# A change to a kernel

A Trainium2 kernel in Tile for eight cores. Each change is traced through the code before it is run; then its result is given, and at the end why.

## The inputs

From the reference program:

~~~python
D_MODEL = 1024
BATCH = 1
SEQ = 128
DEPTH = 2
DEC_BATCH = 1
DEC_SEQ = 512
PAST_LEN = 128
GRID_W = 64
SC_WIDTH = D_MODEL // 2
SC_KERNEL = 3
N_HEADS = 8
QK_DIM = 64
V_DIM = 2 * QK_DIM
ATTN_WIDTH = N_HEADS * V_DIM
CF_WIDTH = D_MODEL // 2
CF_KERNEL = 31
D_FF = 4 * D_MODEL
N_BRANCH = 3
Q_BLOCK = 128
ROPE_BASE = 10000.0
EPS = 1e-6
IN_SIZES = (SC_WIDTH, SC_WIDTH, SC_WIDTH,
            N_HEADS * 2 * QK_DIM, N_HEADS * 2 * QK_DIM, ATTN_WIDTH,
            2 * CF_WIDTH, D_MODEL, D_MODEL, D_MODEL)
IN_COLS = 3 * SC_WIDTH + 2 * N_HEADS * 2 * QK_DIM + ATTN_WIDTH + 2 * CF_WIDTH + N_BRANCH * D_MODEL
kernel_name = "hybrid_diff_flow_gated_branches_step"
_drawn_inputs = setup_float32
def setup_float32(seed: int = 0) -> dict:
    key = jax.random.key(0)
    ks = jax.random.split(key, 40)
    def nrm(i, shape, scale):
        return jax.random.normal(ks[i], shape, jnp.float32) * scale
    def gain(i, shape):
        return 1.0 + 0.05 * jax.random.normal(ks[i], shape, jnp.float32)
    D, L = D_MODEL, DEPTH
    return {
        "x_prompt": nrm(0, (BATCH, SEQ, D), 1.0),
        "x_sample": nrm(1, (DEC_BATCH, DEC_SEQ, D), 1.0),
        "cache_k": nrm(2, (DEC_BATCH, L, PAST_LEN, N_HEADS, 2, QK_DIM), 1.0),
        "cache_v": nrm(3, (DEC_BATCH, L, PAST_LEN, N_HEADS, V_DIM), 1.0),
        "c": nrm(4, (DEC_BATCH, D), 1.0),
        "c_ctx": nrm(5, (D,), 1.0),
        "w_mod": nrm(6, (L, D, 6 * D), 0.5 * D ** -0.5),
        "b_mod": nrm(7, (L, 6 * D), 0.02),
        "g_pre_mix": gain(8, (L, D)),
        "g_post_mix": gain(9, (L, D)),
        "g_pre_mlp": gain(10, (L, D)),
        "g_post_mlp": gain(11, (L, D)),
        "w_in": nrm(12, (L, D, IN_COLS), D ** -0.5),
        "sc_conv_w": nrm(13, (L, SC_KERNEL, SC_WIDTH), SC_KERNEL ** -0.5),
        "sc_w_out": nrm(14, (L, SC_WIDTH, D), SC_WIDTH ** -0.5),
        "lam_q1": nrm(15, (L, QK_DIM), 0.1),
        "lam_k1": nrm(16, (L, QK_DIM), 0.1),
        "lam_q2": nrm(17, (L, QK_DIM), 0.1),
        "lam_k2": nrm(18, (L, QK_DIM), 0.1),
        "subln_g": gain(19, (L, V_DIM)),
        "attn_w_out": nrm(20, (L, ATTN_WIDTH, D), ATTN_WIDTH ** -0.5),
        "cf_conv_w": nrm(21, (L, CF_KERNEL, CF_WIDTH), CF_KERNEL ** -0.5),
        "cf_conv_b": nrm(22, (L, CF_WIDTH), 0.02),
        "cf_ln_g": gain(23, (L, CF_WIDTH)),
        "cf_ln_b": nrm(24, (L, CF_WIDTH), 0.02),
        "cf_w_out": nrm(25, (L, CF_WIDTH, D), CF_WIDTH ** -0.5),
        "cf_b_out": nrm(26, (L, D), 0.02),
        "w_o": nrm(27, (L, D, D), D ** -0.5),
        "w_ff1": nrm(28, (L, D, D_FF), D ** -0.5),
        "w_ff2": nrm(29, (L, D_FF, D), D_FF ** -0.5),
    }
def setup_float32(seed=0):
    import zlib
    import numpy as np
    out = dict(_drawn_inputs(seed))
    spreads = {}
    factors = {'g_post_mlp': 3.016,
     'lam_q1': 7.766,
     'lam_k1': 8.0,
     'lam_q2': 26.003,
     'lam_k2': 6.938,
     'subln_g': 24.623,
     'cf_conv_b': 8.0,
     'cf_ln_g': 27.529,
     'cf_ln_b': 64.0,
     'cf_b_out': 47.271,
     'g_post_mix': 2.789}
    for name, (base, spread) in spreads.items():
        noise = np.random.default_rng([zlib.crc32(name.encode()), seed]).standard_normal(out[name].shape)
        drawn = base * np.exp(spread * noise) if base else spread * noise
        out[name] = __import__('jax').numpy.asarray(drawn.astype(out[name].dtype))
    for name, factor in factors.items():
        out[name] = (out[name] * factor).astype(out[name].dtype)
    return out
def setup_inputs():
    return {k: jnp.asarray(v).astype(jnp.bfloat16) for k, v in setup_float32(0).items()}
~~~

## The kernel

This version passes the check below. Parts that the changes do not touch are left out, as marked.

~~~python
import contextlib
import math
import ml_dtypes
import numpy as np
import concourse.bass as bass
from concourse import mybir
BF = mybir.dt.bfloat16
F32 = mybir.dt.float32
ACT = mybir.ActivationFunctionType
ALU = mybir.AluOpType
AX = mybir.AxisListType
ENG = mybir.EngineType
GROUPS = [list(range(8))]
EPS = 1e-6
def input_shard_spec():
    return {}
def _tables():
    pos = np.arange(512)
    row, col = pos // 64, pos % 64
    inv = 10000.0 ** (-np.arange(16, dtype=np.float64) / 16)
    cos = np.zeros((128, 512), np.float32)
    sin = np.zeros((128, 512), np.float32)
# ... lines 23 to 34 left out
def kernel(tc, ins, outs):
    with contextlib.ExitStack() as ctx:
        _body(tc, ins, outs, ctx)
def _body(tc, ins, outs, ctx):
# ... lines 39 to 44 left out
    ap_ = ctx.enter_context(tc.sbuf_pool(name="acts", bufs=1))
# ... lines 46 to 49 left out
    def bank(b, name, dtype=F32):
        return pP.tile([128, 512 if dtype == F32 else 1024], dtype, name=name, tag=f"b{b}{dtype}", offset=2048 * b)
    def bank2(b, name):
        return pP.tile([128, 1024], F32, name=name, tag=f"bb{b}", offset=2048 * b)
    turn = {"f": 0, "n": 0}
    def psF(name, dtype=F32):
        if turn["n"] == 1:
            return bank(6, name, dtype)
        ring = (6, 7) if turn["n"] == 0 else (6, 0, 1, 2)
        turn["f"] = (turn["f"] + 1) % len(ring)
        return bank(ring[turn["f"]], name, dtype)
    def pair(b, name):
        return [bank(b, name), bank(b + 1, name)]
    def mm(out, lhsT, rhs, start, stop):
        return nc.tensor.matmul(out, lhsT=lhsT, rhs=rhs, start=start, stop=stop)
    def half(t, h):
        return t[h][:, 0:320].rearrange("p (d t) -> p d t", t=80)
    def after(dma, inst):
        tc.add_manual_dep(dma.ins, inst.ins.name, mybir.DependencyInfo(mybir.DependencyClass.Sync, mybir.DependencyReason.DATA), reason="pace the loads")
    cst = cp.tile([128, 1472], BF, name="cst")
# ... lines 70 to 72 left out
    vec = cp.tile([80, 128], BF, name="vec")
# ... lines 74 to 76 left out
    xo = ap_.tile([80, 1024], BF, name="xo")
    nc.sync.dma_start(out=xo[0:64, :], in_=ins["x_sample"][0][bass.ds(pid * 64, 64), :])
    nc.sync.dma_start(out=xo[64:80, :], in_=ins["x_prompt"][0][bass.ds(pid * 16, 16), :])
    wmA = wp_.tile([128, 8, 256], BF, name="wmA", tag="wattn")
    nc.sync.dma_start(out=wmA[:], in_=wm[0].rearrange("(k p) c -> p k c", p=128)[:, :, bass.ds(pid * 256, 256)])
    bm = cp.tile([96, 128], BF, name="bm")
# ... lines 83 to 85 left out
    lamv = cp.tile([1, 4, 128], BF, name="lamv")
    for i, n in enumerate(("lam_q1", "lam_k1", "lam_q2", "lam_k2")):
        g.dma_start(out=lamv[0:1, i, :], in_=ins[n].rearrange("(a l) d -> a (l d)", a=1))
    W = {}
    def kp(w):
        return w.rearrange("(k p) c -> p k c", p=128)
    def small_loads():
        for c0 in (0, 64):
            nc.sync.dma_start(out=sv[0:62, c0:c0 + 64], in_=ins["cf_conv_w"].rearrange("l t c -> (l t) c")[:, bass.ds(pid * 64, 64)])
            nc.sync.dma_start(out=sv[62:68, c0:c0 + 64], in_=ins["sc_conv_w"].rearrange("l t c -> (l t) c")[:, bass.ds(pid * 64, 64)])
            nc.sync.dma_start(out=sv[68:70, c0:c0 + 64], in_=ins["cf_conv_b"][:, bass.ds(pid * 64, 64)])
            nc.sync.dma_start(out=sv[70:86, c0:c0 + 64], in_=ins["cf_ln_g"].rearrange("l (r c) -> (l r) c", c=64))
            nc.sync.dma_start(out=sv[86:102, c0:c0 + 64], in_=ins["cf_ln_b"].rearrange("l (r c) -> (l r) c", c=64))
        nc.sync.dma_start(out=sv[102:104, :], in_=ins["subln_g"][:, :])
        nc.sync.dma_start(out=cfb[0:1, :, :], in_=ins["cf_b_out"].rearrange("(a l) d -> a l d", a=1))
        nc.sync.dma_start(out=cst[:, 448:1472], in_=table[:, 448:1472])
    def load_win(l, between=None):
        wi = kp(ins["w_in"][l])
        qkv = wp_.tile([128, 8, 3, 128], BF, name="wqkv")
# ... lines 105 to 109 left out
        ct = wp_.tile([128, 8, 5, 64], BF, name="wct")
        for slot, off in ((3, 1024), (4, 5120), (1, 512), (2, 4608), (0, 0)):
            r.append(nc.sync.dma_start(out=ct[:, :, slot, :], in_=wi[:, :, bass.ds(pid * 64 + off, 64)]))
        gt = wp_.tile([128, 8, 384], BF, name="wgt")
# ... lines 114 to 117 left out
    def load_cache(l):
        ck = wp_.tile([128, 128], BF, name="ck")
        r = [nc.sync.dma_start(out=ck[:], in_=ins["cache_k"][0, l].rearrange("t h c d -> t (h c d)")[:, bass.ds(pid * 128, 128)])]
        vall = wp_.tile([128, 5, 128], BF, name="vall")
        r.append(nc.sync.dma_start(out=vall[:, 0, :], in_=ins["cache_v"][0, l].rearrange("t h e -> t (h e)")[:, bass.ds(pid * 128, 128)]))
        W["ck"], W["vall"] = ck, vall
        return r
    def load_mid(l):
        aw = wp_.tile([128, 8, 1024], BF, name="wattn")
        sc = wp_.tile([128, 4, 1024], BF, name="wsc")
        cf = wp_.tile([128, 4, 1024], BF, name="wcf")
        wo = wp_.tile([128, 8, 1024], BF, name="wo")
        r = [nc.sync.dma_start(out=aw[:], in_=kp(ins["attn_w_out"][l])),
             nc.sync.dma_start(out=sc[:], in_=kp(ins["sc_w_out"][l])),
             nc.sync.dma_start(out=cf[:], in_=kp(ins["cf_w_out"][l])),
             nc.sync.dma_start(out=wo[:], in_=kp(ins["w_o"][l]))]
        W["aw"], W["sc"], W["cf"], W["wo"] = aw, sc, cf, wo
        return r
    def load_ff(l):
        f1 = wp_.tile([128, 8, 512], BF, name="wff1")
        f2 = wp_.tile([128, 4, 1024], BF, name="wff2")
        r = [nc.sync.dma_start(out=f1[:], in_=kp(ins["w_ff1"][l])[:, :, bass.ds(pid * 512, 512)]),
             nc.sync.dma_start(out=f2[:], in_=kp(ins["w_ff2"][l][bass.ds(pid * 512, 512), :]))]
        W["f1"], W["f2"] = f1, f2
        return r
    def const(name, shape, val, dt=F32):
        t = cp.tile(shape, dt, name=name)
        v.memset(t[:], val)
        return t
# ... lines 147 to 151 left out
    mhalf = const("mhalf", [128, 2], -0.5)
    ones32 = const("ones32", [128, 128], 1.0)
    warm_src = const("warm_src", [128, 512], 0.0, BF)
    cfs = cp.tile([128, 544], BF, name="cfs")
    cfp = cp.tile([128, 160], BF, name="cfp")
    scs = cp.tile([128, 516], BF, name="scs")
    scp = cp.tile([128, 132], BF, name="scp")
    sv = cp.tile([104, 128], BF, name="sv")
    cfb = cp.tile([128, 2, 1024], BF, name="cfb")
    for t in (cfs, cfp, scs, scp, sv, cfb):
        v.memset(t[:], 0.0)
    def warm(n, cols=512):
        t = bank(0, "warm")
        for _ in range(n):
            mm(t[:, 0:cols], ones[:], warm_src[:, 0:cols], True, True)
    dum = sp.tile([128, 1], F32, name="dum")
# ... lines 168 to 170 left out
    cv = cp.tile([128, 16], F32, name="cv")
    v.tensor_copy(cv[:], pv[:, 0:16])
    cth = cp.tile([128, 16], F32, name="cth")
    s.activation(cth[:], cv[:], ACT.Tanh, scale=0.5)
    cT = cp.tile([128, 2, 8], BF, name="cT")
    csil = cp.tile([128, 16], F32, name="csil")
    v.scalar_tensor_tensor(csil[:], cth[:], 1.0, cv[:], ALU.add, ALU.mult)
    v.tensor_scalar(cT[:].rearrange("p a k -> p (a k)"), csil[:], 0.5, None, ALU.mult)
    def mod_mm(pm, w, t, t_out):
        for k in range(8):
            mm(pm[:, t_out * 2:t_out * 2 + 2], w[:, k, t * 128:t * 128 + 128], cT[:, :, k], k == 0, k == 7)
    def send(stream, ops, kind):
        res = []
        with tc.collective(replica_groups=GROUPS, shared_outs=[o for o, _, _ in ops], sems=len(ops), stream=stream) as cc:
            incs = []
            for i, (o, a, pat) in enumerate(ops):
                incs.append(cc.remote_dma_broadcast_einops(o, a, remote_sem=cc.sems[i], **{kind: pat}))
            for i, (o, a, pat) in enumerate(ops):
                res.append(cc.wait_inc(cc.sems[i], incs[i], acquire=[o]))
        return res
    xres = ap_.tile([128, 8, 80], F32, name="xres")
    for hf in range(2):
# ... lines 193 to 198 left out
    vT = cp.tile([128, 80], F32, name="vT")
# ... lines 200 to 203 left out
    mownA = ap_.tile([128, 4], F32, name="mownA")
# ... lines 205 to 207 left out
    bT = cp.tile([128, 2, 48], F32, name="bT")
    v.tensor_copy(bT[:].rearrange("p l k -> p (l k)"), pb[:, 0:96])
    mallA = ap_.tile([128, 8, 4], F32, name="mallA")
    send("m", [(mallA[:], mownA[:], "R p f -> S p R f")], "repeat")
    sqt = ap_.tile([128, 8, 80], BF, name="sqt")
    def stat_mm(pr, k0, k1):
        for k in range(k0, k1):
            mm(pr[0:80, 0:1], sqt[:, k, :], n1024[:], k == 0, k == 7)
    def rstd_a(pr, eps):
        va = sp.tile([80, 1], F32, name="va")
        v.tensor_scalar(va[:], pr[0:80, 0:1], eps, None, ALU.add)
        return va
    def rstd_b(pr, va):
        rs = sp.tile([80, 1], BF, name="rs")
        g.tensor_tensor(rs[:], va[:], mhalf[0:80, 0:1], ALU.pow)
        mm(pr[:, 128:208], rs[:].broadcast_to([80, 128]), ident[0:80, 0:80], True, True)
        rb = sp.tile([128, 80], BF, name="rb")
        s.activation(rb[:], pr[:, 128:208], ACT.Copy)
        return rb
    def bc(rb):
        return rb[:].unsqueeze(1).broadcast_to([128, 4, 80])
    def post_norm_add(pt, gain, eps, ready=None, out=None):
        pg = ap_.tile([128, 8, 80], BF, name="pg", tag="mt")
        pr = psF("pr")
# ... lines 232 to 237 left out
        for h in range(2):
            hs = slice(h * 4, h * 4 + 4)
            if h == 1:
                va = rstd_a(pr, eps)
                warm(2)
            v.tensor_tensor(pg[:, hs], half(pt, h), gain[:, hs], ALU.mult)
        rb = rstd_b(pr, va)
        warm(3)
        for h in range(2):
            hs = slice(h * 4, h * 4 + 4)
            v.tensor_tensor(pg[:, hs], pg[:, hs], bc(rb), ALU.mult)
        for h in range(2):
            hs = slice(h * 4, h * 4 + 4)
            v.tensor_tensor((xres if out is None else out)[:, hs], xres[:, hs], pg[:, hs], ALU.add)
    def pre_norm(S, H):
        pr = psF("pr2")
        xS = ap_.tile([128, 8, 80], BF, name="xS")
        for h in range(2):
            hs = slice(h * 4, h * 4 + 4)
            s.activation(sqt[:, hs], xres[:, hs], ACT.Square)
            stat_mm(pr, h * 4, h * 4 + 4)
        rb = None
        if S is not None:
            for h in range(2):
                hs = slice(h * 4, h * 4 + 4)
                v.tensor_tensor(xS[:, hs], xres[:, hs], S[:, hs], ALU.mult)
        va = rstd_a(pr, EPS)
        if S is not None:
            warm(2)
        rb = rstd_b(pr, va)
        if S is not None:
            warm(6)
        return rb, xS
    def pre_out(rb, xS, H):
        out = []
        for h in range(2):
            hs = slice(h * 4, h * 4 + 4)
            ho = ap_.tile([128, 4, 80], BF, name="hown", tag=f"hown{h}")
            v.tensor_tensor(xS[:, hs], xS[:, hs], bc(rb), ALU.mult)
            i = v.tensor_tensor(ho[:], xS[:, hs], H[:, hs], ALU.add)
            out += [ho[:, 0:2, :], ho[:, 2:4, :]]
        return out, i
    pre = {}
    def prep_sums():
        xb = ap_.tile([128, 8, 80], BF, name="xbf")
        sx = ap_.tile([128, 8, 80], BF, name="sxs", tag="xt")
        v.tensor_copy(xb[:], xres[:])
        s.activation(sx[:], xres[:], ACT.Square)
        pre["xb"], pre["sx"] = xb, sx
    def prep_mm(b):
        pr = bank(b, "prA")
        for k in range(8):
            mm(pr[0:80, 0:1], pre["sx"][:, k, :], n1024[:], k == 0, k == 7)
        ac = pre["ac"] = ap_.tile([80, 1], F32, name="ac")
        v.tensor_scalar(ac[:], pr[0:80, 0:1], EPS, None, ALU.add)
    def prep_fin(S):
        xs = ap_.tile([128, 8, 80], BF, name="xs2", tag="xS")
        v.tensor_tensor(xs[:], pre["xb"][:], S[:], ALU.mult)
        pre["xs"] = xs
    def fuse(key, G, S, dep):
        R = cp.tile([128, 8, 3], BF, name=f"fr{key}")
        after(g.memset(R[:, :, 0:1], 1.0 / 1024), dep)
        sq = cp.tile([128, 8, 2], F32, name=f"fq{key}")
        after(g.tensor_tensor(sq[:], G, G, ALU.mult), dep)
        after(g.tensor_scalar(R[:, :, 1:3], sq[:], 1.0 / 1024, None, ALU.mult), dep)
        U = cp.tile([128, 8, 2], BF, name=f"fu{key}")
        after(g.tensor_scalar(U[:], G, 1.0 / 512, None, ALU.mult), dep)
        GS = cp.tile([128, 8, 2], F32, name=f"fg{key}")
        after(g.tensor_tensor(GS[:], G, S, ALU.mult), dep)
        t = ap_.tile([128, 8, 80], BF, name="gs", tag="on")
# ... lines 308 to 310 left out
    def double_norm(pt, gain, H, ready=None):
        xb, xs, ac = pre["xb"], pre["xs"], pre["ac"]
        R, U, GS = pre["fuse"]
        ps_ = ap_.tile([128, 8, 80], BF, name="ps_", tag="xt")
        u = ap_.tile([128, 8, 80], BF, name="u", tag="vTs")
        pr, prb = bank(6, "pr"), bank(7, "prb")
        hs = [slice(0, 4), slice(4, 8)]
        for h in range(2):
            if ready is not None:
                ready(h)
            s.activation(sqt[:, hs[h]], half(pt, h), ACT.Square)
            for k in range(h * 4, h * 4 + 4):
                mm(pr[0:80, 0:3], sqt[:, k, :], R[:, k, :], k == 0, k == 7)
            v.tensor_tensor(u[:, hs[h]], half(pt, h), xb[:, hs[h]], ALU.mult)
        for k in range(8):
            mm(prb[0:80, 0:2], u[:, k, :], U[:, k, :], k == 0, k == 7)
        va = rstd_a(pr, EPS)
        sq = sp.tile([80, 1], F32, name="sq")
        kinds = ((slice(0, 64), 0), (slice(64, 80), 1))
        for rows, c in kinds:
            v.tensor_copy(sq[rows, :], pr[rows, 1 + c:2 + c])
        rs = sp.tile([80, 1], F32, name="rsf")
        g.tensor_tensor(rs[:], va[:], mhalf[0:80, 0:1], ALU.pow)
        rsb = sp.tile([80, 1], BF, name="rs")
        g.tensor_copy(rsb[:], rs[:])
        v.tensor_tensor(ps_[:, hs[0]], half(pt, 0), GS[:, hs[0]], ALU.mult)
        mm(pr[:, 128:208], rsb[:].broadcast_to([80, 128]), ident[0:80, 0:80], True, True)
        rb = sp.tile([128, 80], BF, name="rb")
        s.activation(rb[:], pr[:, 128:208], ACT.Copy)
        t1 = sp.tile([80, 1], F32, name="t1")
        for rows, c in kinds:
            v.scalar_tensor_tensor(t1[rows, :], sq[rows, :], rs[rows, :], prb[rows, c:c + 1], ALU.mult, ALU.add)
        v.scalar_tensor_tensor(t1[:], t1[:], rs[:], ac[:], ALU.mult, ALU.add)
        v.tensor_scalar(t1[:], t1[:], EPS, None, ALU.max)
        rs2 = sp.tile([80, 1], BF, name="rs2")
        g.tensor_tensor(rs2[:], t1[:], mhalf[0:80, 0:1], ALU.pow)
        v.tensor_tensor(ps_[:, hs[1]], half(pt, 1), GS[:, hs[1]], ALU.mult)
        warm(2)
        mm(prb[:, 128:208], rs2[:].broadcast_to([80, 128]), ident[0:80, 0:80], True, True)
        rb2 = sp.tile([128, 80], BF, name="rb2")
        s.activation(rb2[:], prb[:, 128:208], ACT.Copy)
        warm(6)
        out = []
        v.tensor_tensor(ps_[:, hs[0]], ps_[:, hs[0]], bc(rb), ALU.mult)
        for h in range(2):
            v.tensor_tensor(ps_[:, hs[h]], ps_[:, hs[h]], xs[:, hs[h]], ALU.add)
            if h == 0:
                v.tensor_tensor(ps_[:, hs[1]], ps_[:, hs[1]], bc(rb), ALU.mult)
            ho = ap_.tile([128, 4, 80], BF, name="hown", tag=f"hown{h}")
            v.tensor_tensor(ps_[:, hs[h]], ps_[:, hs[h]], bc(rb2), ALU.mult)
            v.tensor_tensor(ho[:], ps_[:, hs[h]], H[:, hs[h]], ALU.add)
            out += [ho[:, 0:2, :], ho[:, 2:4, :]]
        pre["upd"] = (pt, gain, rb)
        return out
    def update_x():
        pt, gain, rb = pre["upd"]
        pg = ap_.tile([128, 8, 80], BF, name="pg", tag="mt")
        for h in range(2):
            v.tensor_tensor(pg[:, h * 4:h * 4 + 4], half(pt, h), gain[:, h * 4:h * 4 + 4], ALU.mult)
        v.tensor_tensor(pg[:], pg[:], rb[:].unsqueeze(1).broadcast_to([128, 8, 80]), ALU.mult)
        return v.tensor_tensor(xres[:], xres[:], pg[:], ALU.add)
    def gather_h(hown, tag):
        hh = [ap_.tile([128, 2, 8, 2, 80], BF, name=f"{tag}{i}") for i in range(2)]
        send("h", [(hh[i // 2][:, i % 2], hown[i], "R p k j -> S p R k j") for i in range(4)], "repeat")
        return lambda k: hh[k // 4][:, (k % 4) // 2, :, k % 2, :]
    rb0, xS0 = pre_norm(None, None)
    MOD = [cp.tile([128, 48, 2], F32, name=f"mod{l}") for l in range(2)]
    DER = [cp.tile([128, 4, 8, 2], F32, name=f"der{l}") for l in range(2)]
    def bias_mod(eng, l, a, b, src):
        eng.tensor_tensor(MOD[l][:, a:b, :].rearrange("p (r t) c -> p r t c", r=8), src,
                          bT[:, l, a:b].rearrange("p (r t) -> p r t", r=8).unsqueeze(3).broadcast_to([128, 8, (b - a) // 8, 2]), ALU.add)
    def derive(eng, l, i):
        b, add = ((1, 1.0), (2, 0.0), (4, 1.0), (5, 0.0))[i]
        gv = vT[:, 16 + i * 16 + l * 8:16 + i * 16 + l * 8 + 8].unsqueeze(2).broadcast_to([128, 8, 2])
        eng.scalar_tensor_tensor(DER[l][:, i, :, :], MOD[l][:, b * 8:b * 8 + 8, :], add, gv, ALU.add, ALU.mult)
    EXP = {}
    def expand(eng, l, n, dep=None):
        m, d = MOD[l], DER[l]
        src = {"S1": d[:, 0], "G1": d[:, 1], "S2": d[:, 2], "G2": d[:, 3], "H1": m[:, 0:8], "H2": m[:, 24:32]}[n]
        t = ap_.tile([128, 8, 80], BF, name=f"x{n}", tag=f"x{n}")
        for j0, j1, c in ((0, 64, 0), (64, 80, 1)):
            o, a = t[:, :, j0:j1], src[:, :, c:c + 1].broadcast_to([128, 8, j1 - j0])
            i = eng.tensor_copy(o, a)
            if dep is not None:
                after(i, dep)
        EXP[n] = t
    bias_mod(v, 0, 0, 16, mallA[:].rearrange("p r (t c) -> p r t c", c=2))
    derive(v, 0, 0)
    expand(v, 0, "S1")
    expand(g, 0, "H1")
    for h in range(2):
        hs = slice(h * 4, h * 4 + 4)
# ... lines 403 to 412 left out
    for i, (pool, tag) in enumerate(((ap_, "h20"), (ap_, "h21"), (wp_, "kva0"), (wp_, "kva1"), (wp_, "wmx"))):
        t = pool.tile([128, 8, 256], BF, name=f"wmB{i}", tag=tag)
        off = pid * 512 + 2048 + i * 256 if i < 2 else pid * 768 + (i - 2) * 256
        after(nc.sync.dma_start(out=t[:], in_=kp(wm[0 if i < 2 else 1])[:, :, bass.ds(off, 256)]), hown_i)
        wmB.append(t)
    mid_loads = load_mid(0)
    CW, SW, LNG, LNB, SUBG, CVB = [], [], [], [], [], []
    nlam = cp.tile([128, 2], F32, name="nlam")
    svT = cp.tile([128, 104], F32, name="svT")
    def setup_layer(l, dep=None):
        def dp(i):
            if dep is not None:
                after(i, dep)
        wpt = cp.tile([128, 32], BF, name=f"wpt{l}")
# ... lines 427 to 429 left out
        cw = cp.tile([128, 32, 64], BF, name=f"cw{l}")
        dp(g.tensor_tensor(cw[:], ident2.unsqueeze(1).broadcast_to([128, 32, 64]), wpt[:].unsqueeze(2).broadcast_to([128, 32, 64]), ALU.mult))
        CW.append(cw)
        sw = cp.tile([128, 2, 2, 64], BF, name=f"sw{l}")
# ... lines 434 to 439 left out
        lg = cp.tile([128, 2, 8], F32, name=f"lg{l}")
# ... lines 441 to 444 left out
        sg = cp.tile([128, 1], F32, name=f"sg{l}")
        dp(g.tensor_scalar(sg[:], svT[:, 102 + l:103 + l], 1.0 - (0.8 - 0.6 * math.exp(-0.3 * l)), None, ALU.mult))
        SUBG.append(sg)
    def setup_lam():
        lpr = cp.tile([1, 2, 2, 64], F32, name="lpr")
        for i in range(2):
            v.tensor_tensor(lpr[0:1, i].rearrange("p l d -> p (l d)"), lamv[0:1, 2 * i, :], lamv[0:1, 2 * i + 1, :], ALU.mult)
        lsm = cp.tile([1, 4], F32, name="lsm")
        v.tensor_reduce(lsm[:], lpr[:].rearrange("p i l d -> p (i l) d"), AX.X, ALU.add)
        lex = cp.tile([1, 4], F32, name="lex")
        s.activation(lex[:], lsm[:], ACT.Exp)
        lng_ = cp.tile([1, 2], F32, name="lneg")
        v.tensor_tensor(lng_[:], lex[0:1, 2:4], lex[0:1, 0:2], ALU.subtract)
        for l in range(2):
            v.tensor_scalar(lng_[0:1, l:l + 1], lng_[0:1, l:l + 1], -(0.8 - 0.6 * math.exp(-0.3 * l)), None, ALU.add)
        pl = psF("pl")
        mm(pl[:, 0:2], ones32[0:1, :], lng_[:], True, True)
        v.tensor_copy(nlam[:], pl[:, 0:2])
    def setup_vectors():
        pv2 = psF("pv3", BF)
        nc.tensor.transpose(pv2[:, 0:104], sv[:], ident[0:104, 0:104])
        v.tensor_copy(svT[:], pv2[:, 0:104])
    prep_sums()
    kvout = [ap_.tile([128, 2, 128], BF, name=f"kvout{l}") for l in range(2)]
    kva = [None, None]
    for l in range(2):
        qkv, ct, gt, vall, ck = W["qkv"], W["ct"], W["gt"], W["vall"], W["ck"]
        sndY = ap_.tile([128, 8, 80], BF, name="sndY")
        sndO = ap_.tile([128, 8, 80], BF, name="sndO")
        sndG = [ap_.tile([128, 8, 80], BF, name=f"sndG{i}") for i in range(3)]
        rcvY = ap_.tile([128, 8, 80], BF, name="rcvY")
        rcvO = ap_.tile([128, 8, 80], BF, name="rcvO")
        rcvG = [ap_.tile([128, 8, 80], BF, name=f"rcvG{i}") for i in range(3)]
        def pmm(dst, lhs, k, smp):
            j0, j1 = (0, 64) if smp else (64, 80)
            return mm(dst.rearrange("p (r j) -> p r j", r=8), lhs, hh(k)[:, :, j0:j1], k == 0, k == 7)
        pq = [pair(2 * j, n) for j, n in enumerate(("pq", "pk", "pvv"))]
        def qkv_part(j, k0, k1):
            for k in range(k0, k1):
                i = pmm(pq[j][0][:, 0:512], qkv[:, k, j, :], k, True)
            for k in range(k0, k1):
                pmm(pq[j][1][:, 0:128], qkv[:, k, j, :], k, False)
            return i
        for j in range(3):
            qkv_part(j, 0, 2)
        qT = ap_.tile([128, 640], BF, name="qT")
        kT = ap_.tile([128, 768], BF, name="kT")
        raw = [ap_.tile([128, 512], BF, name=f"raw{j}") for j in range(2)]
        rdst = ((qT, 0, 512, 0.125), (kT, 128, 640, 1.0))
        def rope_a(j):
            dst, so, po, sc = rdst[j]
            s.activation(raw[j][:], pq[j][0][:, 0:512], ACT.Copy, scale=sc)
            s.activation(dst[:, po:po + 128], pq[j][1][:, 0:128], ACT.Copy, scale=sc)
        def rope_b(j):
            dst, so, po, sc = rdst[j]
            pw = psF("pw")
            mm(pw[:, 0:512], perm, raw[j][:], True, True)
            t1 = ap_.tile([128, 512], BF, name="rt1")
            t2 = ap_.tile([128, 512], BF, name="rt2")
            v.tensor_tensor(t1[:], raw[j][:], cosT, ALU.mult)
            v.tensor_tensor(t2[:], pw[:, 0:512], sinT, ALU.mult)
            v.tensor_tensor(dst[:, so:so + 512], t1[:], t2[:], ALU.add)
        if l == 0:
            setup_lam()
        prep_mm(7)
        last_qkv = qkv_part(0, 2, 8)
        rope_a(0)
        qkv_part(1, 2, 8)
        rope_a(1)
        rope_b(0)
        qkv_part(2, 2, 8)
        if l == 0:
            setup_vectors()
            setup_layer(0)
        vT_ = ap_.tile([128, 640], BF, name="vTs", tag="vTs")
        s.activation(vT_[:, 0:512], pq[2][0][:, 0:512], ACT.Copy)
        s.activation(vT_[:, 512:640], pq[2][1][:, 0:128], ACT.Copy)
        rope_b(1)
        if l == 1:
            mid_loads = load_mid(1)
            for d in mid_loads[:3]:
                after(d, last_qkv)
            for n in ("G1", "S2", "H2", "G2"):
                expand(g, 1, n, last_qkv)
        xt = ap_.tile([128, 640], BF, name="xt", tag="xt")
        bgs = ap_.tile([128, 8, 40], BF, name="bgs")
        def fill_gen():
            w4 = lambda k: ct[:, k, 3:5, :].rearrange("p a c -> p (a c)")
            w2 = lambda k: ct[:, k, 1:3, :].rearrange("p a c -> p (a c)")
            for (smp, a, b, fs, sc_) in ((True, 0, 512, cfs, scs), (False, 512, 640, cfp, scp)):
                n = b - a
                step = 2 if smp else 8
                pt = psF("pxz")
                for k in range(8):
                    pmm(pt[:, 0:n], w4(k), k, smp)
                    if k % step == step - 1 and k < 7:
                        yield
                s.activation(xt[64:128, a:b], pt[64:128, 0:n], ACT.Tanh, scale=0.5)
                s.activation(xt[0:64, a:b], pt[0:64, 0:n], ACT.Copy)
                yield
                pt1 = psF("pca") if smp or not turn["n"] else bank(5, "pca")
                for k in range(8):
                    pmm(pt1[:, 0:n], w2(k), k, smp)
                    if k % step == step - 1 and k < 7:
                        yield
                v.scalar_tensor_tensor(fs[64:128, 15:15 + n], xt[64:128, a:b], 1.0, pt1[64:128, 0:n], ALU.add, ALU.mult)
                v.tensor_tensor(sc_[0:64, 1:1 + n], xt[0:64, a:b], pt1[0:64, 0:n], ALU.mult)
                v.tensor_copy(fs[0:64, 14:14 + n], fs[64:128, 15:15 + n])
                g.tensor_copy(sc_[64:128, 0:n], sc_[0:64, 1:1 + n])
                yield
            pb_ = psF("pbg")
            for k in range(8):
                for b in range(2):
                    mm(pb_[b * 64:b * 64 + 64, 0:320].rearrange("p (r j) -> p r j", r=8), ct[:, k, 0, :],
                       hh(k).rearrange("p r (j two) -> p r j two", two=2)[:, :, :, 1 - b], k == 0, k == 7)
                if k % 2 == 1 and k < 7:
                    yield
            s.activation(bgs[:].rearrange("p r j -> p (r j)"), pb_[:, 0:320], ACT.Copy)
            yield
            pcv = psF("pcv")
            cw = CW[l][:].rearrange("p (i par) m -> p i (par m)", par=2)
            for i in range(16):
                mm(pcv[:, 0:256], cw[:, i, :], cfs[:, 2 * i:2 * i + 512].rearrange("p (n two) -> p n two", two=2)[:, :, 0], i == 0, i == 15)
                if i % 4 == 3:
                    yield
            for i in range(16):
                mm(pcv[:, 256:320], cw[:, i, :], cfp[:, 2 * i:2 * i + 128].rearrange("p (n two) -> p n two", two=2)[:, :, 0], i == 0, i == 15)
            s.activation(sndY[:, :, 0:32], pcv[:, 0:256].rearrange("p (r j) -> p r j", r=8), ACT.Identity, bias=CVB[l])
            s.activation(sndY[:, :, 32:40], pcv[:, 256:320].rearrange("p (r j) -> p r j", r=8), ACT.Identity, bias=CVB[l])
            psc = bank(5, "psc")
            for (a, b, t) in ((0, 256, scs), (256, 320, scp)):
                n = b - a
# ... lines 577 to 580 left out
            if l == 1:
                after(mid_loads[3], i)
            state["y"] = send("y", [(rcvY[:], sndY[:], "R p S j -> S p R j")], "rearrange")
            yield
            if l == 0:
                pm = psF("pmB")
                for t in range(10):
                    mod_mm(pm, wmB[t // 2], t % 2, t)
                    if t % 2 == 1:
                        yield
                mownB = ap_.tile([128, 20], F32, name="mownB")
                after(mid_loads[3], v.tensor_copy(mownB[:], pm[:, 0:20]))
                mallB = ap_.tile([128, 8, 20], F32, name="mallB")
                send("m", [(mallB[:], mownB[:], "R p f -> S p R f")], "repeat")
                state["mallB"] = mallB
                yield
                yield
                yield
            if l == 0:
                bias_mod(v, 0, 16, 48, state["mallB"][:, :, 0:8].rearrange("p r (t c) -> p r t c", c=2))
                bias_mod(v, 1, 0, 48, state["mallB"][:, :, 8:20].rearrange("p r (t c) -> p r t c", c=2))
                for i in range(1, 4):
                    derive(v, 0, i)
                for i in range(4):
                    derive(v, 1, i)
            for t in (1, 0, 2):
                for hf in range(2):
                    pg = psF("pg")
                    for k in range(8):
                        mm(pg[:, 0:320].rearrange("p (r j) -> p r j", j=80), gt[:, k, t * 128:t * 128 + 128], hh(k)[:, hf * 4:hf * 4 + 4, :], k == 0, k == 7)
                        if k == 3:
                            yield
                    i = s.activation(sndG[t][:, hf * 4:hf * 4 + 4, :], pg[:, 0:320].rearrange("p (r j) -> p r j", j=80), ACT.Sigmoid)
                    state["gate"] = i
                    if hf:
                        send(f"g{t}", [(rcvG[t][:], sndG[t][:], "R p S j -> S p R j")], "rearrange")
                    yield
        state = {}
        fg = fill_gen()
        def fill(n):
            for _ in range(n):
                if next(fg, "end") == "end":
                    return False
            return True
        fill(4)
        pt = bank(4, "pvt", BF)
        for i in range(5):
            nc.tensor.transpose(pt[:, i * 128:i * 128 + 128], vT_[:, i * 128:i * 128 + 128], ident)
# ... lines 629 to 634 left out
        PB = {}
        aT = ap_.tile([128, 5, 4, 128], BF, name="aT", tag="five")
        aTp = ap_.tile([128, 128], BF, name="aTp")
        on = ap_.tile([128, 5, 128], BF, name="on", tag="on")
        exD = {}
        def scores(i, c):
            tiles = []
            if True:
                r0 = c * 64
                t = bank2(2 * c, "pS")
                if i < 4:
                    q0 = i * 128
                    mm(t[:, 0:512], qT[r0:r0 + 64, q0:q0 + 128], kT[r0:r0 + 64, 0:512], True, True)
                    mm(t[:, 512:640], qT[r0:r0 + 64, q0:q0 + 128], kT[r0:r0 + 64, 512:640], True, True)
                else:
                    mm(t[:, 0:128], qT[r0:r0 + 64, 512:640], kT[r0:r0 + 64, 640:768], True, True)
                nk = 640 if i < 4 else 128
                nm = sp.tile([128, 1], F32, name="nm")
                v.tensor_reduce(nm[:], t[:, 0:nk], AX.X, ALU.max, negate=True)
                tiles.append((t, nm, nk))
            return tiles
        def expo(i, c, tiles):
            t, nm, nk = tiles[c]
            e = ap_.tile([128, 640], BF, name="ex", tag=f"ex{i % 2}{c}")
            sm = sp.tile([128, 1], F32, name="sm")
            s.activation(e[:, 0:nk], t[:, 0:nk], ACT.Exp, bias=nm[:], accum_out=sm[:])
            exD[i, c] = (e, sm)
        def scale(i, c):
            e, sm = exD[i, c]
            rc = sp.tile([128, 1], F32, name="rc")
            v.reciprocal(rc[:], sm[:])
            d = sp.tile([128, 128], BF, name="dg")
            if c == 0:
                v.tensor_scalar(d[:], ident, rc[:], None, ALU.mult)
            else:
                v.tensor_scalar(d[:], ident, rc[:], nlam[:, l:l + 1], ALU.mult, ALU.mult)
            exD[i, c] = (e, d)
# ... lines 672 to 685 left out
        PO = {}
        def avmm(i):
# ... lines 688 to 694 left out
            osq = ap_.tile([128, 128], BF, name="osq")
            oss = sp.tile([128, 1], F32, name="oss")
            s.activation(osq[:], po, ACT.Square, accum_out=oss[:])
            oms = sp.tile([128, 1], F32, name="oms")
            v.tensor_scalar(oms[:], oss[:], 1.0 / 128, EPS, ALU.mult, ALU.add)
            ors = sp.tile([128, 1], F32, name="ors")
            g.tensor_tensor(ors[:], oms[:], mhalf[:, 0:1], ALU.pow)
            return po, ors
        def o_scale(i, po, ors):
            v.tensor_scalar(on[:, i, :], po, ors[:], None, ALU.mult)
        def o_out(i):
            pot = PO[i][:, 128:192].bitcast(BF)
            nc.tensor.transpose(pot, on[:, i, :], ident)
            if i < 4:
                v.tensor_scalar(sndO[:, 2 * i:2 * i + 2, 0:64], pot.rearrange("p (r j) -> p r j", r=2), SUBG[l][:], None, ALU.mult)
            else:
                v.tensor_scalar(sndO[:, :, 64:80], pot.rearrange("p (r j) -> p r j", r=8), SUBG[l][:], None, ALU.mult)
        zr, yr = rcvY[:, :, 0:40], rcvY[:, :, 40:80]
        zc = ap_.tile([128, 8, 40], F32, name="zc")
        zq = ap_.tile([128, 8, 40], BF, name="zq")
        yp = ap_.tile([128, 4, 80], BF, name="yp")
        zp = ap_.tile([128, 4, 80], BF, name="zp")
        zt = ap_.tile([128, 8, 40], BF, name="zt")
        def packed(t, par, b):
            return t[par * 64:par * 64 + 64, :, :].rearrange("p r (j two) -> p r j two", two=2)[:, :, :, 1 - b]
        def unpacked(t, par, b):
            return t[b * 64:b * 64 + 64].rearrange("p (r q) j -> p r q j", q=2)[:, :, par, :]
        def ln1():
            pz = state["pz"] = bank(3, "pz")
            for r in range(8):
                mm(pz[:, 0:40], blk, rcvY[:, r, 0:40], r == 0, r == 7)
            v.tensor_tensor(zc[:], zr, pz[:, 0:40].unsqueeze(1).broadcast_to([128, 8, 40]), ALU.subtract)
            s.activation(zq[:], zc[:], ACT.Square)
            for par in range(2):
                for b in range(2):
                    g.tensor_copy(packed(yp, par, b), unpacked(yr, par, b))
        def ln2():
            pz = state["pz"]
            for r in range(8):
                mm(pz[0:40, 64:66], zq[:, r, :], n512b[:], r == 0, r == 7)
            zva = sp.tile([40, 2], F32, name="zva")
            v.tensor_scalar(zva[:], pz[0:40, 64:66], EPS, None, ALU.add)
            zrs = state["zrs"] = sp.tile([40, 2], BF, name="zrs")
            i = g.tensor_tensor(zrs[:], zva[:], mhalf[0:40, :], ALU.pow)
            if l == 0:
                for n in ("S2", "H2", "G1"):
                    expand(g, 0, n, i)
            fuse(f"a{l}", DER[l][:, 1], DER[l][:, 2], i)
        def ln3():
            pz, zrs = state["pz"], state["zrs"]
            for b in range(2):
                mm(pz[b * 64:b * 64 + 64, 128:168], zrs[:, b:b + 1].broadcast_to([40, 64]), ident[0:40, 0:40], True, True)
            v.tensor_tensor(zc[:], zc[:], pz[:, 128:168].unsqueeze(1).broadcast_to([128, 8, 40]), ALU.mult)
            v.tensor_tensor(zc[:], zc[:], LNG[l].unsqueeze(2).broadcast_to([128, 8, 40]), ALU.mult)
            v.tensor_tensor(zc[:], zc[:], LNB[l].unsqueeze(2).broadcast_to([128, 8, 40]), ALU.add)
        def ln4():
            s.activation(zt[:], zc[:], ACT.Tanh)
            for par in range(2):
                for b in range(2):
                    v.scalar_tensor_tensor(packed(zp, par, b), unpacked(zt, par, b), 1.0, unpacked(zc, par, b), ALU.add, ALU.mult)
        order = (4, 0, 1, 2, 3)
        nf = ((2, 2), (2, 2), (2, 2), (2, 2), (2, 2), (2, 2)) if l == 0 else ((2, 2), (2, 2), (2, 2), (2, 1), (2, 1), (2, 1))
        turn["n"] = 1
        rsd = {}
        for n in range(7):
            if n < 5:
                tl = scores(order[n], 0)
            if n >= 2:
# ... lines 763 to 766 left out
                combine(order[n - 1])
            if n < 5:
                expo(order[n], 0, tl)
                expo(order[n], 1, tl)
                scale(order[n], 0)
            if n == 4:
                s.activation(dum[:], mhalf[:, 0:1], ACT.Sigmoid)
                turn["n"] = 2
            if n < 6:
                fill(nf[n][0])
            if n >= 2:
                o_out(order[n - 2])
            if n < 5:
                scale(order[n], 1)
            if n < 6:
                fill(1)
            if 1 <= n <= 5:
                rsd[n - 1] = avmm(order[n - 1])
            if n == 5:
                ln1()
            if n < 6:
                fill(nf[n][1] - 1)
        turn["n"] = 0
        send("o", [(rcvO[:], sndO[:], "R p S j -> S p R j")], "rearrange")
        ln2()
        fill(1)
        ln3()
        fill(2)
        ln4()
        while fill(1):
            pass
        for d in load_ff(l):
            after(d, state["gate"])
        prep_fin(EXP["S2"])
        aw, sc, cf, wo = W["aw"], W["sc"], W["cf"], W["wo"]
        ya, yb, yc = pair(0, "ya"), pair(2, "yb"), pair(4, "yc")
        mt = ap_.tile([128, 3, 8, 80], BF, name="mt", tag="mt")
        def gate(gi, y, h):
            hs = slice(h * 4, h * 4 + 4)
            if gi == 2:
                v.tensor_tensor(mt[:, gi, hs], rcvG[gi][:, hs, :], half(y, h), ALU.mult)
            else:
                s.activation(mt[:, gi, hs], half(y, h), ACT.Copy)
                v.tensor_tensor(mt[:, gi, hs], rcvG[gi][:, hs, :], mt[:, gi, hs], ALU.mult)
# ... lines 811 to 818 left out
        for h in range(2):
            gate(0, ya, h)
            hs = slice(h * 4, h * 4 + 4)
            v.tensor_tensor(mt[:, 1, hs], mt[:, 1, hs], mt[:, 0, hs], ALU.add)
        for d in range(8):
            mm(half(yc, d // 4)[:, d % 4, :], cfb[:, l, d * 128:d * 128 + 128], ones[:, 0:80], True, False)
            for k in range(4):
                mm(half(yc, d // 4)[:, d % 4, :], cf[:, k, d * 128:d * 128 + 128], zp[:, k, :], False, k == 3)
            if d % 4 == 3:
                h = d // 4
                hs = slice(h * 4, h * 4 + 4)
                gate(2, yc, h)
                v.tensor_tensor(mt[:, 2, hs], mt[:, 2, hs], mt[:, 1, hs], ALU.add)
        pw = pair(2, "pwo")
        for kk in range(2):
            for d in range(8):
                for k in range(kk * 4, kk * 4 + 4):
                    mm(half(pw, d // 4)[:, d % 4, :], wo[:, k, d * 128:d * 128 + 128], mt[:, 2, k, :], k == 0 and d % 4 == 0, k == 7 and d % 4 == 3)
        hown = double_norm(pw, EXP["G1"], EXP["H2"])
        h2a = gather_h(hown, "h2")
# ... lines 839 to 845 left out
        kva[l] = wp_.tile([128, 8, 2, 128], BF, name=f"kva{l}")
# ... lines 847 to 850 left out
        ft = ap_.tile([128, 4, 8, 80], BF, name="ft", tag="five")
        for fp in range(2):
            pf = [pair(0, "pf"), pair(4, "pf")] if fp == 0 else [pair(2, "pf"), pair(0, "pf")]
            for kh in range(2):
                for fi in range(2):
                    for hf in range(2):
                        for k in ((0, 1) if kh == 0 else range(2, 8)):
                            f = fp * 2 + fi
                            i = mm(half(pf[fi], hf), f1[:, k, f * 128:f * 128 + 128], h2a(k)[:, hf * 4:hf * 4 + 4, :], k == 0, k == 7)
                        if kh == 1:
                            rl = ap_.tile([128, 4, 80], BF, name="rl", tag=f"rl{hf}")
                            s.activation(rl[:], half(pf[fi], hf), ACT.Relu)
                            v.tensor_tensor(ft[:, f, hf * 4:hf * 4 + 4, :], rl[:], rl[:], ALU.mult)
                if l == 0 and fp == 1 and kh == 0:
                    prep_mm(6)
                if l == 0 and fp == 1 and kh == 1:
                    prep_fin(EXP["S1"])
                if l == 0 and fp == 0 and kh == 1:
                    setup_layer(1, i)
                    for dm in load_win(1) + load_cache(1):
                        after(dm, i)
        fsnd2 = [ap_.tile([128, 2, 8, 2, 80], BF, name=f"fsnd{i}", tag=f"h2{i}") for i in range(2)]
        frcv2 = [ap_.tile([128, 2, 8, 2, 80], BF, name=f"frcv{i}", tag=f"h{i}") for i in range(2)]
        def pieces(t2):
            last = t2[1][:, 1].rearrange("p r d j -> p (r d j)").rearrange("p (d r j) -> p d r j", d=2, r=8)
            return [t2[0][:, 0], t2[0][:, 1], t2[1][:, 0], last[:, 0:1].rearrange("p d r j -> p r d j"), last[:, 1:2].rearrange("p d r j -> p r d j")]
        fsnd, frcv = pieces(fsnd2), pieces(frcv2)
        with tc.collective(replica_groups=GROUPS, shared_outs=frcv, sems=5, stream="f") as cc:
            incs = []
            for d in range(8):
                pf = pair((4, 2, 0)[d % 3], "pf2")
                for hf in range(2):
                    for k in range(4):
                        mm(half(pf, hf), f2[:, k, d * 128:d * 128 + 128], ft[:, k, hf * 4:hf * 4 + 4, :], k == 0, k == 3)
                    pc_ = d // 2 if d < 6 else d - 3
                    dst = fsnd[pc_][:, hf * 4:hf * 4 + 4, d % 2 if d < 6 else 0, :]
                    if hf:
                        s.activation(dst, half(pf, hf), ACT.Copy)
                    else:
                        v.tensor_copy(dst, half(pf, hf))
                if l == 0 and d == 3:
                    s.activation(dum[:], mhalf[:, 0:1], ACT.Exp)
                if d % 2 or d >= 6:
                    incs.append(cc.remote_dma_broadcast_einops(frcv[pc_], fsnd[pc_], remote_sem=cc.sems[pc_], rearrange="R p S d j -> S p R d j"))
            for i in range(5):
                cc.wait_inc(cc.sems[i], incs[i], acquire=[frcv[i]])
        pf = pair(4, "pfs")
        def reduce_piece(p):
            d0, n = ((0, 2), (2, 2), (4, 2), (6, 1), (7, 1))[p]
            for r in range(8):
                mm(half(pf, d0 // 4)[:, d0 % 4:d0 % 4 + n, :], ident, frcv[p][:, r], r == 0, r == 7)
        for i in range(3):
            reduce_piece(i)
        def reduce_half(h):
            if h == 1:
                reduce_piece(3)
                reduce_piece(4)
        xb = ap_.tile([128, 8, 80], BF, name="xb", tag="xS") if l else None
        if l == 0:
# ... lines 910 to 912 left out
            prep_sums()
        else:
            post_norm_add(pf, EXP["G2"], EPS, ready=reduce_half, out=xb)
    yo = ap_.tile([80, 2, 512], BF, name="yo", tag="xo")
    yall = [wp_.tile([80, 8, 512], BF, name=f"yall{h}", tag=("wattn", "wo")[h]) for h in range(2)]
    with tc.collective(replica_groups=GROUPS, shared_outs=[y[:] for y in yall], sems=2, stream="h") as cc:
        incs = []
        for h in range(2):
            pT = psF("pT", BF)
            for k in range(4):
                nc.tensor.transpose(pT[0:80, k * 128:k * 128 + 128], xb[:, h * 4 + k, :], ident)
# ... lines 924 to 932 left out
~~~

## The check

Each version is built for the chip and then run in the instruction-level simulator with its race detector on. The run must end, and the outputs must be finite and agree with the reference within bounds. A version can fail by a data race, a semaphore race, a deadlock, NaN or inf, wrong values, a read of memory that it has not written, or a refusal by the build. The simulator fills memory that was never written with NaN and refuses most reads of bytes that still belong to an earlier tile. Tile gives a tile its slot at its first write; tiles of one tag take their slots in the order in which the code first writes them, while other ready work may be reordered; a deadlock over slots is found when the kernel is built.

## Change 1, to the kernel above

~~~diff
--- before.py
+++ after.py
@@ -284,8 +284,8 @@
         v.tensor_copy(xb[:], xres[:])
         s.activation(sx[:], xres[:], ACT.Square)
         pre["xb"], pre["sx"] = xb, sx
-    def prep_mm(b):
-        pr = bank(b, "prA")
+    def prep_mm():
+        pr = psF("prA")
         for k in range(8):
             mm(pr[0:80, 0:1], pre["sx"][:, k, :], n1024[:], k == 0, k == 7)
         ac = pre["ac"] = ap_.tile([80, 1], F32, name="ac")
@@ -344,18 +344,19 @@
         v.tensor_scalar(t1[:], t1[:], EPS, None, ALU.max)
         rs2 = sp.tile([80, 1], BF, name="rs2")
         g.tensor_tensor(rs2[:], t1[:], mhalf[0:80, 0:1], ALU.pow)
+        v.tensor_tensor(ps_[:, hs[0]], ps_[:, hs[0]], bc(rb), ALU.mult)
+        v.tensor_tensor(ps_[:, hs[0]], ps_[:, hs[0]], xs[:, hs[0]], ALU.add)
         v.tensor_tensor(ps_[:, hs[1]], half(pt, 1), GS[:, hs[1]], ALU.mult)
         warm(2)
         mm(prb[:, 128:208], rs2[:].broadcast_to([80, 128]), ident[0:80, 0:80], True, True)
         rb2 = sp.tile([128, 80], BF, name="rb2")
         s.activation(rb2[:], prb[:, 128:208], ACT.Copy)
-        warm(6)
+        warm(10)
         out = []
-        v.tensor_tensor(ps_[:, hs[0]], ps_[:, hs[0]], bc(rb), ALU.mult)
-        for h in range(2):
-            v.tensor_tensor(ps_[:, hs[h]], ps_[:, hs[h]], xs[:, hs[h]], ALU.add)
-            if h == 0:
+        for h in range(2):
+            if h == 1:
                 v.tensor_tensor(ps_[:, hs[1]], ps_[:, hs[1]], bc(rb), ALU.mult)
+                v.tensor_tensor(ps_[:, hs[1]], ps_[:, hs[1]], xs[:, hs[1]], ALU.add)
             ho = ap_.tile([128, 4, 80], BF, name="hown", tag=f"hown{h}")
             v.tensor_tensor(ps_[:, hs[h]], ps_[:, hs[h]], bc(rb2), ALU.mult)
             v.tensor_tensor(ho[:], ps_[:, hs[h]], H[:, hs[h]], ALU.add)
@@ -457,6 +458,8 @@
         v.tensor_tensor(lng_[:], lex[0:1, 2:4], lex[0:1, 0:2], ALU.subtract)
         for l in range(2):
             v.tensor_scalar(lng_[0:1, l:l + 1], lng_[0:1, l:l + 1], -(0.8 - 0.6 * math.exp(-0.3 * l)), None, ALU.add)
+        return lng_
+    def bcast_lam(lng_):
         pl = psF("pl")
         mm(pl[:, 0:2], ones32[0:1, :], lng_[:], True, True)
         v.tensor_copy(nlam[:], pl[:, 0:2])
@@ -464,6 +467,7 @@
         pv2 = psF("pv3", BF)
         nc.tensor.transpose(pv2[:, 0:104], sv[:], ident[0:104, 0:104])
         v.tensor_copy(svT[:], pv2[:, 0:104])
+    warm(8)
     prep_sums()
     kvout = [ap_.tile([128, 2, 128], BF, name=f"kvout{l}") for l in range(2)]
     kva = [None, None]
@@ -499,14 +503,13 @@
             dst, so, po, sc = rdst[j]
             pw = psF("pw")
             mm(pw[:, 0:512], perm, raw[j][:], True, True)
-            t1 = ap_.tile([128, 512], BF, name="rt1")
-            t2 = ap_.tile([128, 512], BF, name="rt2")
+            t1 = ap_.tile([128, 512], BF, name="rt1", tag="rt1")
+            t2 = ap_.tile([128, 512], BF, name="rt2", tag="rt2")
             v.tensor_tensor(t1[:], raw[j][:], cosT, ALU.mult)
             v.tensor_tensor(t2[:], pw[:, 0:512], sinT, ALU.mult)
             v.tensor_tensor(dst[:, so:so + 512], t1[:], t2[:], ALU.add)
         if l == 0:
-            setup_lam()
-        prep_mm(7)
+            lng_ = setup_lam()
         last_qkv = qkv_part(0, 2, 8)
         rope_a(0)
         qkv_part(1, 2, 8)
@@ -520,6 +523,9 @@
         s.activation(vT_[:, 0:512], pq[2][0][:, 0:512], ACT.Copy)
         s.activation(vT_[:, 512:640], pq[2][1][:, 0:128], ACT.Copy)
         rope_b(1)
+        if l == 0:
+            bcast_lam(lng_)
+        prep_mm()
         if l == 1:
             mid_loads = load_mid(1)
             for d in mid_loads[:3]:
@@ -594,23 +600,24 @@
                 send("m", [(mallB[:], mownB[:], "R p f -> S p R f")], "repeat")
                 state["mallB"] = mallB
                 yield
-                yield
-                yield
-            if l == 0:
-                bias_mod(v, 0, 16, 48, state["mallB"][:, :, 0:8].rearrange("p r (t c) -> p r t c", c=2))
-                bias_mod(v, 1, 0, 48, state["mallB"][:, :, 8:20].rearrange("p r (t c) -> p r t c", c=2))
-                for i in range(1, 4):
-                    derive(v, 0, i)
-                for i in range(4):
-                    derive(v, 1, i)
             for t in (1, 0, 2):
+                if l == 0 and t == 0:
+                    state["der"] = True
+                    bias_mod(v, 0, 16, 48, state["mallB"][:, :, 0:8].rearrange("p r (t c) -> p r t c", c=2))
+                    bias_mod(v, 1, 0, 48, state["mallB"][:, :, 8:20].rearrange("p r (t c) -> p r t c", c=2))
+                    for i in range(1, 4):
+                        derive(v, 0, i)
+                    for i in range(4):
+                        derive(v, 1, i)
                 for hf in range(2):
                     pg = psF("pg")
                     for k in range(8):
                         mm(pg[:, 0:320].rearrange("p (r j) -> p r j", j=80), gt[:, k, t * 128:t * 128 + 128], hh(k)[:, hf * 4:hf * 4 + 4, :], k == 0, k == 7)
                         if k == 3:
                             yield
-                    i = s.activation(sndG[t][:, hf * 4:hf * 4 + 4, :], pg[:, 0:320].rearrange("p (r j) -> p r j", j=80), ACT.Sigmoid)
+                    tg = ap_.tile([128, 320], F32, name="tg", tag=f"rt{1 + hf}")
+                    s.activation(tg[:], pg[:, 0:320], ACT.Tanh, scale=0.5)
+                    i = v.tensor_scalar(sndG[t][:, hf * 4:hf * 4 + 4, :].rearrange("p r j -> p (r j)"), tg[:], 0.5, 0.5, ALU.mult, ALU.add)
                     state["gate"] = i
                     if hf:
                         send(f"g{t}", [(rcvG[t][:], sndG[t][:], "R p S j -> S p R j")], "rearrange")
@@ -753,7 +760,7 @@
                 for b in range(2):
                     v.scalar_tensor_tensor(packed(zp, par, b), unpacked(zt, par, b), 1.0, unpacked(zc, par, b), ALU.add, ALU.mult)
         order = (4, 0, 1, 2, 3)
-        nf = ((2, 2), (2, 2), (2, 2), (2, 2), (2, 2), (2, 2)) if l == 0 else ((2, 2), (2, 2), (2, 2), (2, 1), (2, 1), (2, 1))
+        nf = ((2, 2), (2, 2), (2, 2), (2, 2), (2, 2), (2, 2))
         turn["n"] = 1
         rsd = {}
         for n in range(7):
@@ -770,7 +777,6 @@
                 expo(order[n], 1, tl)
                 scale(order[n], 0)
             if n == 4:
-                s.activation(dum[:], mhalf[:, 0:1], ACT.Sigmoid)
                 turn["n"] = 2
             if n < 6:
                 fill(nf[n][0])
@@ -788,6 +794,8 @@
                 fill(nf[n][1] - 1)
         turn["n"] = 0
         send("o", [(rcvO[:], sndO[:], "R p S j -> S p R j")], "rearrange")
+        while l == 0 and "der" not in state:
+            fill(1)
         ln2()
         fill(1)
         ln3()
@@ -862,7 +870,7 @@
                             s.activation(rl[:], half(pf[fi], hf), ACT.Relu)
                             v.tensor_tensor(ft[:, f, hf * 4:hf * 4 + 4, :], rl[:], rl[:], ALU.mult)
                 if l == 0 and fp == 1 and kh == 0:
-                    prep_mm(6)
+                    prep_mm()
                 if l == 0 and fp == 1 and kh == 1:
                     prep_fin(EXP["S1"])
                 if l == 0 and fp == 0 and kh == 1:
@@ -888,8 +896,6 @@
                         s.activation(dst, half(pf, hf), ACT.Copy)
                     else:
                         v.tensor_copy(dst, half(pf, hf))
-                if l == 0 and d == 3:
-                    s.activation(dum[:], mhalf[:, 0:1], ACT.Exp)
                 if d % 2 or d >= 6:
                     incs.append(cc.remote_dma_broadcast_einops(frcv[pc_], fsnd[pc_], remote_sem=cc.sems[pc_], rearrange="R p S d j -> S p R d j"))
             for i in range(5):
~~~

### Trace

1. Hunks in order:
 - `prep_mm(b)` becomes `prep_mm()`; its tile comes from `psF` instead of bank 7 or 6.
 - `double_norm`: two ops on `ps_[:, hs[0]]` move ahead of the `hs[1]` product; `warm(6)` becomes `warm(10)` in bank 0.
 - `setup_lam` is split; `lng_` is returned, and `bcast_lam` writes `nlam`.
 - `warm(8)` is added before the first `prep_sums()`.
 - Tags `rt1` and `rt2` become explicit.
 - `prep_mm()` and `bcast_lam` move after `rope_b(1)`.
 - `fill_gen`: two yields go; `bias_mod`/`derive` move to the t = 0 gate and set `state["der"]`; Sigmoid becomes Tanh into `tg` (tags rt1/rt2) plus a vector affine op.
 - `nf` is 2,2 in both layers; two `dum` activations go.
 - A `while` loop precedes `ln2()`; the feed-forward `prep_mm()` loses its bank.

2. Does the later `prep_mm` still find `pre["sx"]`? That tile has tag `xt`, in the single-buffer pool `ap_`. The next writer of the tag in the loop is `xt = ap_.tile([128, 640], BF, name="xt", tag="xt")`, first written in `fill_gen`, which starts at `fill(4)`, after `prep_mm()`. The matmuls therefore precede that first write in code order, in both layers. `ac` is written there and first read by `double_norm`. Closed by the position of the call.

3. Which bank does it get? `turn["n"]` is 0 at all three calls, so the ring is (6, 7). The loop holds `pq` in banks 0 to 5, and the earlier psF tiles (`pw`, `pv3`, `pl`) are each finished by a vector or scalar read before their ring slot returns. In the feed-forward part `pf` takes pairs 0, 4, 2 and 0, so 6 and 7 are free of them; `pr` and `prb` of `double_norm` were read to completion earlier. The group starts with `k == 0`, and no other group is open in that bank. No two accumulation groups meet.

4. The `double_norm` arithmetic. Before, half 0: GS product, times rb, plus xs, times rb2, plus H. After: the same five operations, with the first three moved earlier. Half 1: the product `half(pt, 1)*GS` stands before the loop, then at h = 1 rb, xs, rb2 and H. Could the early multiply wait on itself through the vector queue? `rb` comes from `s.activation(rb[:], pr[:, 128:208], ACT.Copy)`, which needs `rsb`, hence `va`; all vector ops in that chain come earlier. `rs2` needs `t1`, also earlier. There is no cycle, and `xs` was made by `prep_fin` before the call.

5. The extra warms: `bank(0, "warm")` writes full matmuls with start True, and nothing reads the tile. The one before `prep_sums()` comes before `pq[0]` takes banks 0 and 1, so its slot is released first. In `double_norm` the norm input sits in pair 2 (mixer) or pair 4 (feed-forward), not bank 0.

6. Is `nlam` written before its first read? `bcast_lam(lng_)` runs for l = 0 after `rope_b(1)`; the first reader is `scale(i, 1)` in the attention loop, much later. `lng_` is a local of `_body` assigned under `l == 0` and used under `l == 0`. Layer 1 reuses `nlam`. Closed.

7. The new `tg` tiles: [128, 320] F32 is 1280 bytes against 1024 for `rt1`, so 256 bytes more per tag. That is small, and no total can be formed. First writes in tag rt1: `t1` of `rope_b(0)`, `t1` of `rope_b(1)`, then `tg` for hf = 0 at t = 1, 0, 2, then layer 1's `t1`. Each predecessor's last reader (the vector add, or the `tensor_scalar`) is traced before the next first write. rt2 runs alike with hf = 1. No later owner is needed for an earlier one to finish, so no slot deadlock appears.

8. Legality and value of the gate. ScalarE reads PSUM and writes SBUF fp32; VectorE reads SBUF and writes bf16. The output slice of 4 by 80 is contiguous, so "p (r j)" has 320 elements, equal to `tg`. 0.5·tanh(x/2)+0.5 is the sigmoid exactly. The Trainium skill's ScalarE page puts tanh in the same set as exp, with a budget of 4 ULP, so accuracy stays within bf16 rounding. The removed `dum` activations produced no value used in the printed lines; per that page the compiler places the table loads.

9. `state["gate"]` is now a vector instruction; `after(d, state["gate"])` reads `.ins.name`, as it does for `v.tensor_copy(mownB...)`. It only paces the load.

10. When is DER ready? Yields for l = 0: sample xz and ca 8, prompt 2 (10), bg 4 (14), conv 4 (18), y send (19), `pmB` 5 (24), m send (25). Gate t = 1: 26, 27, 28, 29. Fills: 4, then 6 trips of 2+1+1 = 24, so 28. At the loop's end the generator stands at k == 3 of t = 1, hf = 1, and `der` is absent. The `while` calls `fill(1)`: the 29th sends g1; the 30th sets `der`, traces `bias_mod` and `derive`, and stops at k == 3 of t = 0. The loop ends after two trips, and `ln2` with its `expand(g, 0, n, i)` and `fuse` follows. The reads of MOD and DER thus come after their writes in trace order. `nf` has six entries and n < 6.

11. Could the vector queue, waiting for `mallB`, hold up a peer? The peers' `mownB` copies and the m send precede the wait in every core's identical code, so the wait depends only on earlier work. `mallB` itself is acquired by `wait_inc` in `send`.

12. Layer 1: 19 yields, then 12 gate yields. 28 fills reach t = 2, hf = 0, k == 3, so g1 and g0 now go before the "o" send, alike on every core, each on its own stream. At n = 4, `turn["n"] = 2` comes after the last `scores`; banks 0, 1, 2 then serve `pg` after `expo` is done with those tiles. `ln1` uses bank 3, outside ring (6, 0, 1, 2). The open `pg` is in that ring or 6/7 and is closed before `ya = pair(0, "ya")`, since `while fill(1)` drains the generator. The banks of `combine` and `avmm` are left out; nothing is concluded from them.

13. Weighing: no fault was found. The riskiest new accesses are the DER and MOD reads in `ln2`, closed by `while l == 0 and "der" not in state:`, and the sharing of tags rt1/rt2, closed by the ordering in step 7. The forecast is a pass, with some doubt left for the hidden bank use and the SBUF space.

Verdict before the run: it passes the check (chance of passing: 86 in 100).

### Result

The version passed the check.

## Why change 1 passed

A near version read memory that it had not written, or went out of bounds:

~~~text
concourse.bass_interp.WorkerFailure: Worker process crashed during simulation: 1 (exit code 1), 2 (exit code 1), 4 (exit code 1), 5 (exit code 1), 6 (exit code 1), 7 (exit code 1)
Worker 1 raised RuntimeError: Attempt to read data for sbuf tensor der0_245 (id: 41) accessed memory that's uninitialized
(The other workers' errors are in this exception's `raised`, and on stderr.)
~~~

From that version to this one:

~~~diff
--- before.py
+++ after.py
@@ -602,5 +602,6 @@
                 yield
             for t in (1, 0, 2):
-                if l == 0 and t == 2:
+                if l == 0 and t == 0:
+                    state["der"] = True
                     bias_mod(v, 0, 16, 48, state["mallB"][:, :, 0:8].rearrange("p r (t c) -> p r t c", c=2))
                     bias_mod(v, 1, 0, 48, state["mallB"][:, :, 8:20].rearrange("p r (t c) -> p r t c", c=2))
@@ -794,4 +795,6 @@
         turn["n"] = 0
         send("o", [(rcvO[:], sndO[:], "R p S j -> S p R j")], "rearrange")
+        while l == 0 and "der" not in state:
+            fill(1)
         ln2()
         fill(1)
~~~

The riskiest point is `ln2()`, which reads `DER` and `MOD` through `expand(g, 0, n, i)` and `fuse`, while their writes now sit inside the generator at the t = 0 gate.

Recounted for layer 0 from the printed lines: 25 yields come before the gates, so gate t = 1 holds yields 26 to 29. `fill(4)` plus six trips of four gives 28 steps, and `derive` is reached only on step 30. The line that keeps this right is `while l == 0 and "der" not in state:`. It takes two more steps, so all writes are traced before `ln2()`.

The near version had no such loop and put the block at `t == 2`, which is step 34. `ln2()` was therefore traced after step 28, and the message `sbuf tensor der0_245` "accessed memory that's uninitialized" fits. The reader is likely `expand` of "S2", the first use of `d[:, 2]` there; the message does not name the instruction.

In the kernel before the change, three yields followed the m send, so the block ran on step 28, just in time. The deciding rule comes from the code: the trace order of the generator's steps. The message shows the unwritten read. That `t == 0` without the loop would fail as well follows from 28 < 30; not run.

On a chip. No chip run of this version is shown, and a pass in the simulator leaves that open.

The trace in hindsight. The forecast was right, decided by step 10, whose count (28 steps, `derive` on the 30th, two trips of the loop) recounts correctly.

Step 4 is false where it says "with the first three moved earlier". The diff moves two operations of half 0, the multiply by `bc(rb)` and the add of `xs`; the `GS` product already stood earlier. The conclusion survives.

Step 10 rests on part of `fill_gen` left out before the y send. The earlier kernel's pass limits this: one more yield there would have put `derive` after `ln2()`. Step 12 left the banks of `combine` and `avmm` open, and step 7 formed no space total; the pass settles both for the build and simulator.

To carry over. When a block that writes tiles moves inside a generator driven by counted `fill` calls, count the steps up to the first reader and look for the line that forces the generator past the writes before that reader is traced.
